# A change to a kernel

A Trainium2 kernel in raw Bass. Each change is traced through the code before it is run; then its result is given, and at the end why.

## The inputs

From the reference program:

~~~python
D_MODEL = 1024
BATCH = 1
SEQ = 256
DEPTH = 1
EPS = 1e-6
ROPE_THETA = 10000.0
Q_BLOCK = 128
A_HEADS = 8
A_HEAD_DIM = 64
A_WIDTH = A_HEADS * A_HEAD_DIM
MOBA_BLOCK = 256
MOBA_TOPK = 3
B_HEADS = 8
B_NOPE = 64
B_ROPE = 32
B_QK = B_NOPE + B_ROPE
B_V = 64
B_Q_RANK = 384
B_KV_RANK = 256
B_WIDTH = B_HEADS * B_V
D_FF = 4 * D_MODEL
IN_SPLITS = (A_WIDTH, A_WIDTH, A_WIDTH, B_Q_RANK, B_KV_RANK, B_ROPE, D_MODEL, D_MODEL)
IN_WIDTH = sum(IN_SPLITS)
kernel_name = "hybrid_gated_moba_mla_block"
_drawn_inputs = setup_inputs
def setup_inputs(seed: int = 0) -> dict:
    key = jax.random.key(seed)
    ks = jax.random.split(key, 15)
    def dense(k, fan_in, shape):
        return jax.random.normal(k, shape, jnp.float32) * fan_in ** -0.5
    def gain(k, shape):
        return 1.0 + 0.02 * jax.random.normal(k, shape, jnp.float32)
    return {
        "x": jax.random.normal(ks[0], (BATCH, SEQ, D_MODEL), jnp.float32),
        "g_mix": gain(ks[1], (DEPTH, D_MODEL)),
        "w_in": dense(ks[2], D_MODEL, (DEPTH, D_MODEL, IN_WIDTH)),
        "b_gate": 0.02 * jax.random.normal(ks[3], (DEPTH, 2, D_MODEL), jnp.float32),
        "g_cq": gain(ks[4], (DEPTH, B_Q_RANK)),
        "w_q_up": dense(ks[5], B_Q_RANK, (DEPTH, B_Q_RANK, B_HEADS * B_QK)),
        "g_ckv": gain(ks[6], (DEPTH, B_KV_RANK)),
        "w_kv_up": dense(ks[7], B_KV_RANK, (DEPTH, B_KV_RANK, B_HEADS * (B_NOPE + B_V))),
        "w_o_a": dense(ks[8], A_WIDTH, (DEPTH, A_WIDTH, D_MODEL)),
        "w_o_b": dense(ks[9], B_WIDTH, (DEPTH, B_WIDTH, D_MODEL)),
        "w_out": dense(ks[10], D_MODEL, (DEPTH, D_MODEL, D_MODEL)),
        "g_mlp": gain(ks[11], (DEPTH, D_MODEL)),
        "w_ff1": dense(ks[12], D_MODEL, (DEPTH, D_MODEL, D_FF)),
        "w_ff2": dense(ks[13], D_FF, (DEPTH, D_FF, D_MODEL)),
        "g_final": gain(ks[14], (D_MODEL,)),
    }
def setup_inputs(seed=0):
    import zlib
    import numpy as np
    out = dict(_drawn_inputs(seed))
    spreads = {}
    factors = {'g_mix': 8.0, 'b_gate': 8.0, 'g_cq': 8.0, 'g_ckv': 8.0, 'g_mlp': 9.054, 'g_final': 8.278}
    for name, (base, spread) in spreads.items():
        noise = np.random.default_rng([zlib.crc32(name.encode()), seed]).standard_normal(out[name].shape)
        drawn = base * np.exp(spread * noise) if base else spread * noise
        out[name] = jnp.asarray(drawn.astype(out[name].dtype))
    for name, factor in factors.items():
        out[name] = (out[name] * factor).astype(out[name].dtype)
    return out
~~~

## The kernel

This version passes the check below. Parts that the changes do not touch are left out, as marked.

~~~python
from contextlib import ExitStack
import numpy as np
import concourse.bass as bass
from concourse import mybir
F32 = mybir.dt.float32
F32R = mybir.dt.float32r
BF16 = mybir.dt.bfloat16
ALU = mybir.AluOpType
ACT = mybir.ActivationFunctionType
AX_X = mybir.AxisListType.X
P = 128
SEQ, D = 256, 1024
TT = SEQ // P
KT = D // P
A_HEADS, A_DIM = 8, 64
A_WIDTH = A_HEADS * A_DIM
B_HEADS, B_NOPE, B_ROPE, B_V = 8, 64, 32, 64
B_QK = B_NOPE + B_ROPE
Q_RANK, KV_RANK = 384, 256
D_FF = 4 * D
EPS = 1e-6
# ... lines 22 to 25 left out
ROOT_D = float(D) ** 0.5
QUART = 256
HALF = 512
# ... lines 29 to 34 left out
NGATE = 2 * D // HALF
# ... lines 36 to 39 left out
SLOTS = 4
SLOT_W = 2048
# ... lines 42 to 61 left out
S_BANK = 4
# ... lines 63 to 65 left out
QK_BANK = (7, 4, 5, 6)
# ... lines 67 to 70 left out
X_PARTS = ((0, 0, KT), (1, 0, 4), (1, 4, KT))
# ... lines 72 to 74 left out
X_BANK = {(0, 0): 4, (0, 1): 5, (0, 2): 2, (0, 3): 3, (1, 0): 4, (1, 1): 5, (1, 2): 3, (1, 3): 3}
X_COL = {(1, 3): P}
BOTH_BANK = {4: 6, 5: 7, 6: 2, 7: 2}
BOTH_READY = {4: 1, 5: 2, 6: 4, 7: 4}
ROW_BANK = (2, 3, 0, 1)
U_BANK = 4
# ... lines 81 to 94 left out
def hybrid_block(nc, x, g_mix, w_in, b_gate, g_cq, w_q_up, g_ckv, w_kv_up, w_o_a, w_o_b, w_out,
# ... lines 96 to 104 left out
    with ExitStack() as ctx:
        def sb(name, shape, dt):
            return ctx.enter_context(nc.sbuf_tensor(name, shape, dt))
        def sem(name):
            return ctx.enter_context(nc.semaphore(name))
        raw = sb("raw", [P, SLOTS, SLOT_W], F32)
        whi = sb("whi", [P, SLOTS, SLOT_W], F32R)
        wlo = sb("wlo", [P, SLOTS, SLOT_W], F32R)
        xs = sb("xs", [P, TT, D], F32)
# ... lines 114 to 119 left out
        prob = sb("prob", [P, 4, HALF], F32)
# ... lines 121 to 132 left out
        ssq = sb("ssq", [P, 15], F32)
        var = sb("var", [P, 12], F32)
# ... lines 135 to 138 left out
        with ExitStack() as mixer:
            gates = mixer.enter_context(nc.sbuf_tensor("gates", [P, TT, 2 * D], F32))
            v_a = mixer.enter_context(nc.sbuf_tensor("v_a", [P, TT, A_WIDTH], F32))
            v_b = mixer.enter_context(nc.sbuf_tensor("v_b", [P, TT, B_HEADS * B_V], F32))
            qkT_a = mixer.enter_context(nc.sbuf_tensor("qkT_a", [P, 2, 4, SEQ], F32))
        t3_raw = sb("t3_raw", [P, 2, HALF], F32)
        t24_raw = sb("t24_raw", [P, 2, HALF], F32)
        t_hi = sb("t_hi", [P, 2, 3 * HALF], F32R)
        t_lo = sb("t_lo", [P, 2, 3 * HALF], F32R)
        ps = ctx.enter_context(nc.psum_tensor("ps", [P, 8, HALF], F32))
        N_MIX, N_CQ, N_CKV, N_MLP, N_FIN = 0, 2, 4, 6, 8
        R_QA, R_QB = 10, 12
        SSQ_MLP, SSQ_FIN = 6, 10
        cq_rows = gates[:, 1, 0:TT * Q_RANK].rearrange("p (t n) -> p t n", t=TT)
        ckv_rows = gates[:, 1, TT * Q_RANK:TT * (Q_RANK + KV_RANK)].rearrange("p (t n) -> p t n", t=TT)
        g_mlp_row = qkT_b[:, 1, 0:4, :].rearrange("p a b -> p (a b)")
        g_fin_row = qkT_b[:, 1, 4:8, :].rearrange("p a b -> p (a b)")
        oT_hi = lat_hi[:, :, :].rearrange("p (path k) s -> p path k s", path=2)
        oT_lo = lat_lo[:, :, :].rearrange("p (path k) s -> p path k s", path=2)
        t3_hi, t3_lo = ([t[:, p, 0:HALF] for p in range(2)] for t in (t_hi, t_lo))
        t24_hi, t24_lo = ([t[:, p, HALF:3 * HALF] for p in range(2)] for t in (t_hi, t_lo))
# ... lines 160 to 165 stand in the diff
        gmix_landed = sem("gmix_landed")
        glat_landed = sem("glat_landed")
        gains_turned = sem("gains_turned")
        gcol_ready = sem("gcol_ready")
        warm_ready = sem("warm_ready")
        tab_landed = sem("tab_landed")
        bias_landed = sem("bias_landed")
        grow_landed = sem("grow_landed")
        k_landed = [sem(f"k_landed{k}") for k in range(3)]
        k_high = [sem(f"k_high{k}") for k in range(2)]
        k_low = sem("k_low")
        even_high = sem("even_high")
        even_low = sem("even_low")
        first_landed = sem("first_landed")
        raw_landed = [sem(f"raw_landed{s}") for s in range(SLOTS)]
        out_stored = sem("out_stored")
        zeroed = sem("zeroed")
        const_ready = sem("const_ready")
# ... lines 184 to 192 left out
        ssq_done = sem("ssq_done")
# ... lines 194 to 237 left out
        uT_lo_done = sem("uT_lo_done")
        ff_done = sem("ff_done")
        w1_hi = sem("w1_hi")
        w1_lo = sem("w1_lo")
        w2_hi = sem("w2_hi")
        w2_lo = sem("w2_lo")
        last_hi = sem("last_hi")
        last_lo = sem("last_lo")
        t3_landed = [sem(f"t3_landed{p}") for p in range(2)]
        t1_summed = [sem(f"t1_summed{p}") for p in range(2)]
        t3_summed = [sem(f"t3_summed{p}") for p in range(2)]
        t_part = sem("t_part")
        t24_ready = sem("t24_ready")
        s_part = sem("s_part")
        left_hi = sem("left_hi")
        left_lo = sem("left_lo")
        rows0_done = sem("rows0_done")
        rows0_read = sem("rows0_read")
# ... lines 256 to 267 stand in the diff
        fin_rows = sem("fin_rows")
        fin_rows_act = sem("fin_rows_act")
        out_stored_act = sem("out_stored_act")
        ACT_READ = {CQ: (lat_rows, 2), CKV: (lat_rows, 4), VA: (act_read, 2), QB0: (rows_act, 2),
                    QB1: (rows_act, 4), KVB0: (rows_act, 6), KVB1: (rows_act, 8)}
        DVE_READ = {CKV: (krope_done, 2), KA: (rows_dve, 2), QA: (rows_dve, 4), QB0: (rows_dve, 6),
                    QB1: (rows_dve, 8)}
        DVE_READ.update({GATE0 + q: (gate_lin, TT * (q + 1)) for q in range(NGATE)})
        def used(u):
            for c in range(CHUNKS):
                first, n, _ = UNITS_OF[c]
                if first <= u < first + n:
                    if u < first + n - 1:
                        return chunk_half, 1 + sum(UNITS_OF[b][1] == 2 for b in range(c))
                    return chunk_done, TT * (c + 1)
            if u < U_OUT:
                return y_done, 4 + u - U_WO + 1
            if u < U_FF:
                return mix_done, 3 + (u - U_OUT) // 2
# ... lines 287 to 313 left out
        def _(sp):
            def load_unit(u):
                s, src = u % SLOTS, unit_source(u)
                dst = raw[:, s, 0:unit_width(u)].rearrange("p (k n) -> p k n", k=src.shape[1])
                if u >= SLOTS:
                    sp.wait_ge(wlo_ready, 2 * (u - SLOTS) + 2)
                sp.dma_start(dst, src).then_inc(raw_landed[s], 16)
            def load_first(u, k0, k1, landed):
                src = unit_source(u)
                dst = raw[:, u, 0:unit_width(u)].rearrange("p (k n) -> p k n", k=src.shape[1])
                sp.dma_start(dst[:, k0:k1, :], src[:, k0:k1, :]).then_inc(landed, 16)
            def load_x(i):
                t, cols = X_PARTS[i][0], slice(X_PARTS[i][1] * P, X_PARTS[i][2] * P)
                sp.dma_start(xs[:, t, cols], x_v[:, t, cols]).then_inc(x_landed[i], 16)
            def ff_slot(j):
                return raw[:, (U_FF + j) % SLOTS, :]
            def load_w1(c, p):
# ... lines 331 to 334 left out
                cols = c * HALF + p * 256
                sp.dma_start(ff_slot(p).rearrange("p (k n) -> p k n", k=KT),
                             w1_v[:, :, cols:cols + 256]).then_inc(raw_landed[(U_FF + p) % SLOTS], 16)
# ... lines 338 to 340 left out
            def load_w2(c, p):
                if c == 1:
                    sp.wait_ge(wlo_ready, 2 * (U_FF + 2 + p) + 2)
                elif c > 1:
# ... lines 345 to 347 left out
                if 1 <= c < FAST:
                    sp.dma_start(t3_raw[:, p, :], w2_rows(c, p)[:, 0, HALF:D]).then_inc(t3_landed[p], 16)
# ... lines 350 to 376 left out
            for n in range(2):
                sp.wait_ge(fin_rows_act, n + 1)
                sp.dma_start(out_v[:, 0, n * HALF:(n + 1) * HALF],
                             final_rows[:, 0, n * HALF:(n + 1) * HALF]).then_inc(out_stored, 16)
            for n in range(2):
                cols = slice(HALF + n * QUART, HALF + (n + 1) * QUART)
                sp.wait_ge(fin_rows, n + 1)
                sp.dma_start(out_v[:, 1, cols], final_rows[:, 1, cols]).then_inc(out_stored, 16)
# ... lines 385 to 387 left out
        def _(pool):
# ... lines 389 to 405 left out
            def inverse_root(src, dst, w, width, rest=EPS):
                pool.tensor_scalar(var[:, dst:dst + w], src, 1.0 / width, rest, ALU.mult,
                                   ALU.add).then_inc(var_done, 1)
                n_var[0] += 1
                pool.wait_ge(var_done, n_var[0])
                pool.tensor_tensor(rstd[:, dst:dst + w], var[:, dst:dst + w], neg_half[:, 0:w],
# ... lines 412 to 414 left out
            def scaled(src, dst, factor):
                pool.tensor_scalar(rstd[:, dst:dst + TT], rstd[:, src:src + TT], factor, None,
                                   ALU.mult).then_inc(rstd_done, 1)
                n_rstd[0] += 1
            pool.wait_ge(ssq_done, 2)
            inverse_root(ssq[:, N_MIX:N_MIX + TT], N_MIX, TT, D)
            scaled(N_MIX, R_QA, SCALE_A)
            pool.wait_ge(ssq_done, 4)
            inverse_root(ssq[:, N_CQ:N_CQ + TT], N_CQ, TT, Q_RANK)
            scaled(N_CQ, R_QB, SCALE_B)
            pool.wait_ge(ssq_done, 6)
            inverse_root(ssq[:, N_CKV:N_CKV + TT], N_CKV, TT, KV_RANK)
# ... lines 427 to 432 left out
            pool.dma_start(g_fin_row, g_final.partition_broadcast(P)).then_inc(grow_landed, 16)
            def sum_blocks(c, p):
# ... lines 435 to 437 left out
                pool.dma_start(raw[:, s, HALF:2 * HALF], rows_of[:, 0, 0:HALF], accum_op=ALU.add)\
                    .then_inc(t1_summed[p], 16)
                pool.wait_ge(t3_landed[p], 16 * c)
                pool.dma_start(t3_raw[:, p, :], rows_of[:, 1, HALF:D], accum_op=ALU.add)\
                    .then_inc(t3_summed[p], 16)
            for t in range(TT):
                first = ssq[:, SSQ_MLP + 2 * t:SSQ_MLP + 2 * t + 1]
                pool.wait_ge(ssq_done, 6 + 2 * t + 1)
                pool.tensor_scalar(var[:, 10:11], first, 1.0 / D, EPS, ALU.mult, ALU.add).then_inc(var_done, 1)
                n_var[0] += 1
                pool.wait_ge(var_done, n_var[0])
                pool.wait_ge(ssq_done, 6 + 2 * t + 2)
                inverse_root(ssq[:, SSQ_MLP + 2 * t + 1:SSQ_MLP + 2 * t + 2], N_MLP + t, 1, D, var[:, 10:11])
            for c in range(1, FAST):
                for p in range(2):
                    sum_blocks(c, p)
            pool.wait_ge(grow_landed, 32)
            pool.tensor_scalar(g_fin_row, g_fin_row, ROOT_D, None, ALU.mult).then_inc(gfin_ready, 1)
            pool.wait_ge(gfin_ready, 1)
            pool.wait_ge(fin_sum, 1)
            pool.tensor_tensor(rstd[:, N_FIN:N_FIN + 1], var[:, N_FIN:N_FIN + 1], neg_half[:, 0:1],
                               ALU.pow).then_inc(fin_rstd, 1)
            pool.wait_ge(fin_res, 3)
# ... lines 461 to 467 stand in the diff
            pool.tensor_tensor(rstd[:, N_FIN + 1:N_FIN + 2], var[:, N_FIN + 1:N_FIN + 2], neg_half[:, 0:1],
                               ALU.pow).then_inc(fin_rstd, 1)
        RSTD_MIX, RSTD_QA, RSTD_CQ, RSTD_QB, RSTD_CKV, RSTD_MLP, RSTD_FIN = 1, 2, 3, 4, 5, 6, 8
        @block.scalar
        def _(act):
            def copy(dst, src, scale=1.0):
                return nc.scalar.activation(dst, src, ACT.Copy, scale=scale)
            def high(u, h):
                s, w = u % SLOTS, unit_width(u) // 2
                if h == 0:
                    act.wait_ge(raw_landed[s], 16 * (u // SLOTS + 1))
                    if u >= SLOTS:
                        act.wait_ge(*used(u - SLOTS))
                copy(whi[:, s, h * w:(h + 1) * w], raw[:, s, h * w:(h + 1) * w]).then_inc(whi_ready, 1)
            def high_unit(u):
                high(u, 0)
                high(u, 1)
            def squares(src, n, col, junk):
                nc.scalar.activation(junk, src, ACT.Square, accum_out=ssq[:, col:col + 1]).then_inc(ssq_done, 1)
# ... lines 487 to 489 left out
            def qkT_copy(e):
                act.wait_ge(qk_turned, e + 1)
                bank = QK_BANK[e % 4]
                src = ps[:, bank, :].rearrange("p (b s) -> p b s", b=4)
                if e < 4:
                    which, t = 1 - e // 2, e % 2
                    copy(qkT_a[:, which, :, t * P:(t + 1) * P], src).then_inc(qkT_ready, 1)
                elif e < 8:
                    c, t = (e - 4) // 2, e % 2
                    copy(qkT_b[0:B_QK, 0, 4 * c:4 * c + 4, t * P:(t + 1) * P],
                         src[0:B_QK, :, :]).then_inc(qkT_ready, 1)
                else:
                    c, t = (e - 8) // 2, e % 2
                    for odd in range(2):
                        m = copy(qkT_b[0:B_NOPE, 1, 4 * c + odd:4 * c + 4:2, t * P:(t + 1) * P],
                                 src[odd * B_NOPE:(odd + 1) * B_NOPE, 0:2, :])
                    m.then_inc(qkT_ready, 1)
            def up_rows(c, t):
                src = chunk(c, t).rearrange("p (h n) -> p h n", h=4)
                slot = 2 * ((c - QB0) % 2) + t
                dst = rows[:, slot, 0:4 * B_QK].rearrange("p (h n) -> p h n", h=4)[:, :, 0:B_NOPE]
                if c >= KVB0:
                    dst = rows[:, slot, 0:4 * B_NOPE].rearrange("p (h n) -> p h n", h=4)
# ... lines 513 to 516 left out
                    copy(v_b[:, t, h * B_V:(h + 4) * B_V].rearrange("p (h n) -> p h n", h=4),
                         src[:, :, B_NOPE:B_NOPE + B_V], r)
# ... lines 519 to 522 left out
                copy(dst, src[:, :, 0:B_NOPE], r).then_inc(rows_act, 1)
# ... lines 524 to 541 left out
            def first_high(k):
                w = slice(k * Q_RANK, (k + 1) * Q_RANK)
# ... lines 544 to 551 left out
            def second_high(k):
                w = slice((k - 4) * Q_RANK, (k - 3) * Q_RANK)
# ... lines 554 to 565 left out
            for t in range(TT):
                high_unit(2 + t)
                squares(xs[:, t, :], D, N_MIX + t, rows[:, 2 * t:2 * t + 2, :].rearrange("p a b -> p (a b)"))
# ... lines 569 to 573 left out
            for t in range(TT):
                squares(cq_rows[:, t, :], Q_RANK, N_CQ + t, prob[:, 2 + t, 0:Q_RANK])
# ... lines 576 to 581 left out
            for t in range(TT):
                squares(ckv_rows[:, t, :], KV_RANK, N_CKV + t, prob[:, 2 + t, 0:KV_RANK])
# ... lines 584 to 619 left out
            def exps(g):
# ... lines 621 to 625 left out
                for i, h in enumerate(heads):
                    cols = slice(i * keys, (i + 1) * keys)
                    e = nc.scalar.activation(prob[:, g % 2, cols], ps[:, S_BANK + g % 2, cols], ACT.Exp,
                                             bias=negmax[:, g, i:i + 1],
                                             accum_out=rowsum[:, 2 * path + t, h:h + 1])
# ... lines 631 to 642 left out
            def pT_copy(g):
# ... lines 644 to 646 left out
                copy(prob[:, 2 + g % 2, :], ps[:, T_BANK[g % 2], :]).then_inc(pT_ready, 1)
# ... lines 648 to 682 left out
            def res_squares(i, done, col):
                act.wait_ge(done, i + 1)
                t, n = divmod(i, 2)
                squares(xs[:, t, n * HALF:(n + 1) * HALF], HALF, col + i, prob[:, i, :])
            res_squares(0, res_done, SSQ_MLP)
            res_squares(1, res_done, SSQ_MLP)
# ... lines 689 to 693 left out
            res_squares(2, res_done, SSQ_MLP)
            high(31, 1)
            res_squares(3, res_done, SSQ_MLP)
# ... lines 697 to 699 left out
            def relu(c, p):
                act.wait_ge(u_done, c * 2 + p + 1)
                nc.scalar.activation(prob[:, p, :], ps[:, 4 + p, :], ACT.Relu).then_inc(u_act, 1)
# ... lines 703 to 728 left out
            def relu_square(c, p):
                act.wait_ge(u_done, c * 2 + p + 1)
                nc.scalar.activation(prob[:, p, :], ps[:, U_BANK, :], ACT.Relu).then_inc(u_act, 1)
                act.wait_ge(u_act, c * 2 + p + 1)
                nc.scalar.activation(rows[:, 2 * p + 1, :], prob[:, p, :], ACT.Square).then_inc(u_sq, 1)
# ... lines 734 to 777 left out
            mlp_chunk(1, first=True)
            with act.Fori(2, FAST - 1) as c:
                mlp_chunk(c)
            mlp_chunk(FAST - 1, last=True)
            u_high(0)
            act.wait_ge(w2_used, 2 * FAST)
            copy(p1_copy, ps[:, P1, :]).then_inc(p1_read, 1)
            high_last(1)
            relu_square(FAST, 1)
            u_high(1)
            def final_act(t, n):
                if t == 0:
                    act.wait_ge(fin_gain, n + 1)
                else:
                    act.wait_ge(fin_scaled, 1)
                act.wait_ge(fin_rstd, t + 1)
                cols = slice(n * HALF, (n + 1) * HALF)
                copy(final_rows[:, t, cols], final_rows[:, t, cols],
                     rstd[:, N_FIN + t:N_FIN + t + 1]).then_inc(fin_rows_act, 1)
# ... lines 797 to 812 stand in the diff
            act.dma_start(out_v[:, 1, 0:HALF], final_rows[:, 1, 0:HALF]).then_inc(out_stored_act, 16)
        @block.vector
        def _(dve):
            def low(u, h):
                s, w = u % SLOTS, unit_width(u) // 2
                dve.wait_ge(whi_ready, 2 * u + h + 1)
                nc.vector.tensor_tensor(wlo[:, s, h * w:(h + 1) * w], raw[:, s, h * w:(h + 1) * w],
                                        whi[:, s, h * w:(h + 1) * w].bitcast(F32),
                                        ALU.subtract).then_inc(wlo_ready, 1)
            def low_unit(u):
                low(u, 0)
                low(u, 1)
            def chunk(c, t):
                dve.wait_ge(chunk_done, TT * c + t + 1)
                return ps[:, 2 * (c % 2) + t, 0:SHAPE[c][0]]
            n_rot = [0]
            def rotate(src, dst, tab, t, r, heads, dim, tmp_a, tmp_b, done, before):
                if before:
                    dve.wait_ge(done, before)
# ... lines 832 to 836 left out
                nc.vector.scalar_tensor_tensor(out=a, in0=src, scalar=r, in1=cos, op0=ALU.mult, op1=ALU.mult)
                nc.vector.scalar_tensor_tensor(out=b[:, :, 0:half], in0=src[:, :, half:dim], scalar=r,
                                               in1=sin[:, :, 0:half], op0=ALU.mult, op1=ALU.mult)
                nc.vector.scalar_tensor_tensor(out=b[:, :, half:dim], in0=src[:, :, 0:half], scalar=r,
                                               in1=sin[:, :, half:dim], op0=ALU.mult,
                                               op1=ALU.mult).then_inc(rope_part, 1)
                n_rot[0] += 1
                dve.wait_ge(rope_part, n_rot[0])
                nc.vector.tensor_tensor(dst, a, b, ALU.add).then_inc(done, 1)
            def rotate_a(c):
                for t in range(TT):
                    src = chunk(c, t).rearrange("p (h n) -> p h n", h=A_HEADS)
                    col = (N_MIX if c == KA else R_QA) + t
                    slot = 2 * (c - KA) + t
                    rotate(src, rows[:, slot, :].rearrange("p (h n) -> p h n", h=A_HEADS), tab_a, t,
                           rstd[:, col:col + 1], A_HEADS, A_DIM, prob[:, 0, :],
                           prob[:, 1, :], rows_dve, slot)
            def rotate_qb(c):
                for t in range(TT):
                    src = chunk(c, t).rearrange("p (h n) -> p h n", h=4)[:, :, B_NOPE:B_QK]
                    slot = 2 * (c - QB0) + t
                    dve.wait_ge(rows_act, slot + 1)
                    dst = rows[:, slot, 0:4 * B_QK].rearrange("p (h n) -> p h n", h=4)[:, :, B_NOPE:B_QK]
                    rotate(src, dst, tab_b, t, rstd[:, R_QB + t:R_QB + t + 1], 4, B_ROPE,
                           prob[:, 0, 0:4 * B_ROPE], prob[:, 1, 0:4 * B_ROPE], rows_dve, 4 + slot)
            nc.vector.memset(warm[:, :], 0.0).then_inc(warm_ready, 1)
            def split_low(k, rows_of, src, hi_done):
                dve.wait_ge(xT_hi_done, hi_done)
                nc.vector.scalar_tensor_tensor(out=xT_lo[:, k, rows_of], in0=src, scalar=gcol[:, k:k + 1],
                                               in1=xT_hi[:, k, rows_of].bitcast(F32),
                                               op0=ALU.mult, op1=ALU.subtract).then_inc(xT_lo_done, 1)
            def x_low(t, k):
                col = X_COL.get((t, k), 0)
                split_low(k, slice(t * P, (t + 1) * P), ps[:, X_BANK[t, k], col:col + P],
                          TURNED.index((t, 3 if t and k == 2 else k)) + 1)
            def x_low_both(k):
                split_low(k, slice(0, SEQ), ps[:, BOTH_BANK[k], k % 2 * SEQ:(k % 2 + 1) * SEQ],
                          len(TURNED) + BOTH_READY[k])
            def first_low(k):
                w = slice(k * Q_RANK, (k + 1) * Q_RANK)
                dve.wait_ge(*(k_high[k], 1) if k < 2 else (whi_ready, k - 1))
                nc.vector.tensor_tensor(wlo[:, 0, w], raw[:, 0, w], whi[:, 0, w].bitcast(F32),
# ... lines 879 to 889 left out
            for k in range(4, KT):
                x_low_both(k)
                w = slice((k - 4) * Q_RANK, (k - 3) * Q_RANK)
                dve.wait_ge(*(even_high, k // 2 - 1) if k % 2 == 0 else (whi_ready, k // 2 + 1))
                nc.vector.tensor_tensor(wlo[:, 1, w], raw[:, 1, w], whi[:, 1, w].bitcast(F32),
# ... lines 895 to 906 left out
            for k in range(5):
                dve.wait_ge(latT_hi, min(k // 2 * 2 + 2, 5))
                nc.vector.scalar_tensor_tensor(out=lat_lo[:, k, :],
# ... lines 910 to 912 left out
                                               op0=ALU.mult, op1=ALU.subtract).then_inc(latT_lo, 1)
# ... lines 914 to 929 left out
            def row_max(g):
                path, t, heads = GROUPS[g]
                keys, n = P * (t + 1), len(heads)
                src = ps[:, S_BANK + g % 2, :].rearrange("p (h k) -> p h k", h=n)
                diag = src[:, :, t * P:keys]
                dve.wait_ge(scored, g // 2 + 1)
                nc.vector.tensor_tensor(diag, diag, bcast(causal[:, :], n), ALU.add).then_inc(masked, 1)
                dve.wait_ge(masked, g + 1)
                nc.vector.tensor_reduce(negmax[:, g, 0:n], src, AX_X, ALU.max, negate=True).then_inc(max_ready, 1)
            def p_scale(g):
                path, t, heads = GROUPS[g]
                keys, n = P * (t + 1), len(heads)
                of = slice(heads[0], heads[-1] + 1, 2)
# ... lines 943 to 946 left out
                p = prob[:, g % 2, :].rearrange("p (h k) -> p h k", h=n)
                nc.vector.tensor_tensor(p, p, r.unsqueeze(2).broadcast_to([P, n, keys]),
                                        ALU.mult).then_inc(p_scaled, 1)
# ... lines 950 to 956 left out
            def gate_rows(q):
                for t in range(TT):
                    g = gates[:, t, q * HALF:(q + 1) * HALF]
                    nc.vector.scalar_tensor_tensor(out=g, in0=chunk(GATE0 + q, t),
                                                   scalar=rstd[:, N_MIX + t:N_MIX + t + 1], in1=g,
                                                   op0=ALU.mult, op1=ALU.add).then_inc(gate_lin, 1)
# ... lines 963 to 980 left out
            def gated(i):
# ... lines 982 to 984 left out
                for path in range(2):
# ... lines 986 to 988 left out
                    m = nc.vector.scalar_tensor_tensor(out=prob[:, path, :],
                                                       in0=gates[:, t, q * HALF:(q + 1) * HALF],
                                                       scalar=1.0, in1=ps[:, Y_BANK[i] + path, :],
                                                       op0=ALU.add, op1=ALU.mult)
                m.then_inc(m_part, 1)
                dve.wait_ge(m_part, i + 1)
                nc.vector.tensor_tensor(rows[:, i, :], prob[:, 0, :], prob[:, 1, :], ALU.add)\
                    .then_inc(m_rows, 1)
            def turned_low(j, hi_done, ready, t, half, scale):
                dve.wait_ge(hi_done, j + 1)
                nc.vector.scalar_tensor_tensor(out=xT_lo[:, 4 * half:4 * half + 4, t * P:(t + 1) * P],
# ... lines 1000 to 1002 left out
                                               op0=ALU.mult, op1=ALU.subtract).then_inc(ready, 1)
# ... lines 1004 to 1016 left out
            def residual(i, done, ready):
                t, n = divmod(i, 2)
                dve.wait_ge(done, i + 1)
                xr = xs[:, t, n * HALF:(n + 1) * HALF]
                nc.vector.tensor_tensor(xr, ps[:, ROW_BANK[i], :], xr, ALU.add).then_inc(ready, 1)
            def h_norm(t):
# ... lines 1023 to 1026 left out
                for n in range(2):
                    cols = slice(n * HALF, (n + 1) * HALF)
                    nc.vector.scalar_tensor_tensor(out=rows[:, 2 * t + n, :], in0=xs[:, t, cols],
                                                   scalar=rstd[:, N_MLP + t:N_MLP + t + 1],
                                                   in1=g_mlp_row[:, cols], op0=ALU.mult, op1=ALU.mult)\
                        .then_inc(h_rows, 1)
            residual(0, mix_done, res_done)
            residual(1, mix_done, res_done)
            dve.wait_ge(res_done, 2)
            h_norm(0)
            residual(2, mix_done, res_done)
# ... lines 1038 to 1042 left out
            residual(3, mix_done, res_done)
# ... lines 1044 to 1050 left out
            def low_w1(c, p, halves=(0, 1)):
                s, w = (U_FF + p) % SLOTS, SLOT_W // 2
                for h in halves:
                    dve.wait_ge(w1_hi, c * 4 + 2 * p + h - 3)
                    nc.vector.tensor_tensor(wlo[:, s, h * w:(h + 1) * w], raw[:, s, h * w:(h + 1) * w],
                                            whi[:, s, h * w:(h + 1) * w].bitcast(F32),
                                            ALU.subtract).then_inc(w1_lo, 1)
            def block_sums(c, p, first=False):
# ... lines 1059 to 1064 left out
                nc.vector.tensor_tensor(t2, b12, b22, ALU.add).then_inc(t_part, 1)
                dve.wait_ge(t_part, c * 2 + p - 1)
                nc.vector.tensor_tensor(t4, t2, b21, ALU.add).then_inc(t24_ready, 1)
            def low_blocks(c, p, n):
                s, w = (U_FF + 2 + p) % SLOTS, SLOT_W // 2
                dve.wait_ge(w2_hi, n + 1)
                nc.vector.tensor_tensor(wlo[:, s, w:], raw[:, s, w:], whi[:, s, w:].bitcast(F32),
                                        ALU.subtract).then_inc(w2_lo, 1)
                dve.wait_ge(w2_hi, n + 2)
                nc.vector.tensor_tensor(wlo[:, s, 0:w], raw[:, s, 0:w], whi[:, s, 0:w].bitcast(F32),
# ... lines 1075 to 1085 left out
            def low_last(p):
                s, w = (U_FF + 2 + p) % SLOTS, SLOT_W // 2
                for h in range(2):
                    dve.wait_ge(last_hi, 2 * p + h + 1)
                    nc.vector.tensor_tensor(wlo[:, s, h * w:(h + 1) * w], raw[:, s, h * w:(h + 1) * w],
                                            whi[:, s, h * w:(h + 1) * w].bitcast(F32),
                                            ALU.subtract).then_inc(last_lo, 1)
            def left_sums(c, p):
# ... lines 1094 to 1099 left out
                nc.vector.tensor_tensor(r[:, S2, :], r[:, S1, :], r[:, A11, :], ALU.add).then_inc(s_part, 1)
# ... lines 1101 to 1110 left out
            def add_rows0(t):
# ... lines 1112 to 1115 left out
                for n in range(2):
                    xr = xs[:, t, n * HALF:(n + 1) * HALF]
                    nc.vector.tensor_tensor(xr, ps[:, ROW_BANK[2 * t + n], :], xr, ALU.add).then_inc(rows0_read, 1)
            def combine_banks():
                c11, c12, c21, c22 = (xs[:, t, n * HALF:(n + 1) * HALF] for t in range(TT) for n in range(2))
                dve.wait_ge(w2_used, 2 * FAST)
                dve.wait_ge(rows0_read, 4)
                nc.vector.tensor_tensor(c11, ps[:, P2, :], c11, ALU.add).then_inc(bank_read, 1)
# ... lines 1124 to 1126 left out
                nc.vector.scalar_tensor_tensor(out=q_sum, in0=ps[:, P5, :], scalar=-1.0, in1=v_sum, op0=ALU.mult,
                                               op1=ALU.add).then_inc(bank_read, 1)
                nc.vector.scalar_tensor_tensor(out=c12, in0=ps[:, P3, :], scalar=-1.0, in1=c12, op0=ALU.mult,
                                               op1=ALU.add).then_inc(bank_read, 1)
                nc.vector.tensor_tensor(c21, ps[:, P4, :], c21, ALU.add).then_inc(bank_read, 1)
                dve.wait_ge(bank_read, 5)
                nc.vector.tensor_tensor(c21, ps[:, P7, :], c21, ALU.add).then_inc(bank_read, 1)
                nc.vector.scalar_tensor_tensor(out=c22, in0=ps[:, P7, :], scalar=-1.0, in1=c22, op0=ALU.mult,
                                               op1=ALU.add).then_inc(bank_read, 1)
            def combine_rows():
                c11, c12, c21, c22 = (xs[:, t, n * HALF:(n + 1) * HALF] for t in range(TT) for n in range(2))
                dve.wait_ge(bank_read, 7)
                nc.vector.tensor_tensor(c11, c11, p1_copy, ALU.add).then_inc(comb_part, 1)
                nc.vector.tensor_tensor(c12, c12, q_sum, ALU.add).then_inc(comb_part, 1)
                nc.vector.tensor_tensor(c21, c21, v_sum, ALU.subtract).then_inc(comb_part, 1)
                nc.vector.tensor_tensor(c22, c22, q_sum, ALU.add).then_inc(comb_part, 1)
                dve.wait_ge(comb_part, 4)
            def square(c, p):
                dve.wait_ge(u_act, c * 2 + p + 1)
                nc.vector.scalar_tensor_tensor(out=prob[:, 2 + p, :], in0=ps[:, 4 + p, :], scalar=0.0,
                                               in1=prob[:, p, :], op0=ALU.max, op1=ALU.mult)\
# ... lines 1148 to 1181 left out
            u_rows_low(1)
            low_w1(1, 1)
            block_sums(1, 0, first=True)
            low_sums(0, 0)
            low_blocks(1, 0, 2)
            add_rows0(0)
            mlp_chunk(1, first=True)
            with dve.Fori(2, FAST - 1) as c:
                mlp_chunk(c)
            mlp_chunk(FAST - 1, last=True)
            u_low(0)
            combine_banks()
            low_last(1)
            u_low(1)
            combine_rows()
            def gain(n):
                cols = slice(n * HALF, (n + 1) * HALF)
                dve.wait_ge(fin_res, n + 1)
                nc.vector.tensor_tensor(final_rows[:, 0, cols], xs[:, 0, cols], g_fin_row[:, cols],
                                        ALU.mult).then_inc(fin_gain, 1)
            dve.wait_ge(gfin_ready, 1)
            residual(0, ff_done, fin_res)
            gain(0)
            residual(1, ff_done, fin_res)
            gain(1)
            dve.wait_ge(ssq_done, 12)
# ... lines 1208 to 1235 stand in the diff
                m.then_inc(done, 1)
            def blocks(ap, w=P):
                return [ap[:, b * w:(b + 1) * w] for b in range(4)]
            def proj(c, k, row_blocks=range(TT)):
                first, n, kts = UNITS_OF[c]
                w, kn = SHAPE[c]
                u = first + k // kts
                if u == 0:
                    pe.wait_ge(k_low if k < 2 else wlo_ready, k % 2 + 1)
                elif u == 1:
                    pe.wait_ge(*(even_low, k // 2 - 1) if k % 2 == 0 else (wlo_ready, k // 2 + 1))
                elif k % kts == 0:
                    pe.wait_ge(wlo_ready, 2 * u + (1 if kts % 2 == 0 else 2))
                elif kts % 2 == 0 and k % kts == kts // 2:
                    pe.wait_ge(wlo_ready, 2 * u + 2)
                if k == 0 and c - 2 in ACT_READ:
                    pe.wait_ge(*ACT_READ[c - 2])
                if k == 0 and c - 2 in DVE_READ:
                    pe.wait_ge(*DVE_READ[c - 2])
                up = QB0 <= c <= KVB1
                a_hi, a_lo, k0 = (lat_hi, lat_lo, 0 if c < KVB0 else 3) if up else (xT_hi, xT_lo, 0)
                for t in row_blocks:
                    m = product(ps[:, 2 * (c % 2) + t, 0:w],
                                a_hi[:, k0 + k, t * P:(t + 1) * P], a_lo[:, k0 + k, t * P:(t + 1) * P],
                                whi[:, u % SLOTS, k % kts * w:(k % kts + 1) * w],
                                wlo[:, u % SLOTS, k % kts * w:(k % kts + 1) * w],
# ... lines 1262 to 1269 left out
            def turn_qk(e):
# ... lines 1271 to 1280 left out
                elif e >= 4:
# ... lines 1282 to 1292 left out
            def keep_busy(n, bank=0):
                for _ in range(n):
                    nc.tensor.matmul(ps[:, bank, 0:P], warm[:, :], warm[:, :], start=True, stop=True)
            keep_busy(WARM_UP[0])
            def turn_x(t, k):
                if k < 4:
                    bank, col = X_BANK[t, k], X_COL.get((t, k), 0)
                else:
                    bank, col = BOTH_BANK[k], k % 2 * SEQ + t * P
                return nc.tensor.transpose(ps[:, bank, col:col + P], xs[:, t, k * P:(k + 1) * P], ident[:, :])
# ... lines 1303 to 1314 left out
            def first_part(k):
                w = slice(k * Q_RANK, (k + 1) * Q_RANK)
                return ps[:, 0, 0:Q_RANK], xT_hi[:, k, 0:P], xT_lo[:, k, 0:P], whi[:, 0, w], wlo[:, 0, w]
            def highs(k):
                dst, a_hi, _, b_hi, _ = first_part(k)
                pe.wait_ge(xT_hi_done, TURNED.index((0, k)) + 1)
                pe.wait_ge(*(k_high[k], 1) if k < 2 else (whi_ready, k - 1))
                nc.tensor.matmul(dst, a_hi, b_hi, start=(k == 0), stop=False)
            def x_lows(k):
                dst, _, a_lo, b_hi, _ = first_part(k)
                pe.wait_ge(xT_lo_done, TURNED.index((0, k)) + 1)
                nc.tensor.matmul(dst, a_lo, b_hi, start=False, stop=False)
            def w_lows(k):
                dst, a_hi, _, _, b_lo = first_part(k)
                pe.wait_ge(*(k_low, k + 1) if k < 2 else (wlo_ready, k - 1))
                nc.tensor.matmul(dst, a_hi, b_lo, start=False, stop=False)
# ... lines 1331 to 1388 left out
            def scores(pair):
# ... lines 1390 to 1398 left out
                for i, h in enumerate(heads):
                    dst = ps[:, S_BANK + i % 2, i // 2 * keys:(i // 2 + 1) * keys]
# ... lines 1401 to 1405 left out
                    m = nc.tensor.matmul(dst, q[:, t * P:(t + 1) * P], k[:, 0:keys], start=True, stop=True)
                m.then_inc(scored, 1)
            def turn_p(g):
# ... lines 1409 to 1411 left out
                elif g % 2 == 0:
                    pe.wait_ge(pT_ready, g - 1)
                turn(T_BANK[g % 2], blocks(prob[:, g % 2, :]), P, p_turned)
            def values(pair):
# ... lines 1416 to 1424 left out
                for i in range(len(GROUPS[2 * pair][2])):
                    for kb in range(t + 1):
                        for g in (2 * pair, 2 * pair + 1):
                            h, b = GROUPS[g][2][i], i * (t + 1) + kb
                            m = nc.tensor.matmul(ps[h % 2 * 64:h % 2 * 64 + 64, O_BANK, h // 2 * P:(h // 2 + 1) * P],
                                                 v[:, kb, h * 64:(h + 1) * 64],
                                                 prob[:, 2 + g % 2, b * P:(b + 1) * P],
# ... lines 1432 to 1446 left out
            def mixer_out(i):
                t, n = divmod(i, 2)
                for path in range(2):
# ... lines 1450 to 1452 left out
                    if path == 0:
# ... lines 1454 to 1456 left out
                        elif i == 1:
# ... lines 1458 to 1460 left out
                    for k in range(4):
                        m = product(ps[:, Y_BANK[i] + path, :], oT_hi[:, path, k, t * P:(t + 1) * P],
                                    oT_lo[:, path, k, t * P:(t + 1) * P],
                                    whi[:, u % SLOTS, k * HALF:(k + 1) * HALF],
                                    wlo[:, u % SLOTS, k * HALF:(k + 1) * HALF], k == 0, k == 3)
# ... lines 1466 to 1471 left out
            def out_proj(i, k0, k1):
                t, n = divmod(i, 2)
                for k in range(k0, k1):
# ... lines 1475 to 1477 left out
                    m = product(ps[:, ROW_BANK[i], :], xT_hi[:, k, t * P:(t + 1) * P], xT_lo[:, k, t * P:(t + 1) * P],
                                whi[:, u % SLOTS, k % 4 * HALF:(k % 4 + 1) * HALF],
                                wlo[:, u % SLOTS, k % 4 * HALF:(k % 4 + 1) * HALF], k == 0, k == KT - 1)
# ... lines 1481 to 1504 left out
            def mlp_in(p):
                s = (U_FF + p) % SLOTS
                four = ps[:, U_BANK, :].rearrange("p (b s) -> p b s", b=4)
                for f, dst in enumerate((four[:, 0:4:3, :], four[:, 1:3, :])):
                    for k in range(KT):
                        w = slice(k * 256 + f * P, k * 256 + (f + 1) * P)
                        h_hi, h_lo = (h[:, k, :].rearrange("p (t s) -> p t s", t=TT) for h in (xT_hi, xT_lo))
                        m = product(dst, whi[:, s, w], wlo[:, s, w], h_hi, h_lo, k == 0, k == KT - 1)
                return m
            def mlp_out_rows(t, p):
                s = (U_FF + 2 + p) % SLOTS
                for f in range(2):
                    a = (slice(None), 2 * p + f, slice(t * P, (t + 1) * P))
                    for n in range(2):
                        w = slice(f * D + n * HALF, f * D + (n + 1) * HALF)
                        m = product(ps[:, ROW_BANK[2 * t + n], :], lat_hi[a], lat_lo[a], whi[:, s, w], wlo[:, s, w],
                                    p == 0 and f == 0, p == 1 and f == 1)
                return m
            def mlp_out_last(t, p, n):
# ... lines 1524 to 1543 stand in the diff
                mlp_in(p).then_inc(u_done, 1)
            def mlp_products(c, p, first=False, end=False):
                s = (U_FF + 2 + p) % SLOTS
                pe.wait_ge(left_lo, c * 2 + p - 1)
                pe.wait_ge(w2_lo, c * 8 + 4 * p - 4)
                for bank, a, b in PRODUCTS:
                    if first and bank in ROW_BANK:
                        pe.wait_ge(rows0_read, ROW_BANK.index(bank) + 1)
                    a = slice(a * P, (a + 1) * P)
                    if b < T3:
                        w = slice(b * HALF, (b + 1) * HALF)
                        b_hi, b_lo = whi[:, s, w], wlo[:, s, w]
                    elif b == T3:
                        b_hi, b_lo = t3_hi[p], t3_lo[p]
                    else:
                        w = slice((b - T2) * HALF, (b - T2 + 1) * HALF)
                        b_hi, b_lo = t24_hi[p][:, w], t24_lo[p][:, w]
                    m = product(ps[:, bank, :], left_hi_of[p][:, a], left_lo_of[p][:, a], b_hi, b_lo, first, end)
                m.then_inc(w2_used, 1)
            def mlp_in_rows(t, k0, k1):
                for k in range(k0, k1):
                    s, w = (U_FF + k // 4) % SLOTS, slice(k % 4 * HALF, (k % 4 + 1) * HALF)
                    if t == 0 and k % 2 == 0:
                        pe.wait_ge(wlo_ready, 2 * U_FF + k // 2 + 1)
                    m = product(ps[:, 4 + t, :], xT_hi[:, k, t * P:(t + 1) * P], xT_lo[:, k, t * P:(t + 1) * P],
                                whi[:, s, w], wlo[:, s, w], k == 0, k == KT - 1)
                if k1 == KT:
                    m.then_inc(u_done, 1)
            def turn_u(t):
                pe.wait_ge(u_sq, t + 1)
                turn(6 + t, blocks(prob[:, 2 + t, :]), P, u_turned)
# ... lines 1575 to 1585 left out
            for t in range(TT):
                pe.wait_ge(uT_lo_done, t + 1)
                for p in range(2):
# ... lines 1589 to 1595 left out
                    elif p == 0:
# ... lines 1597 to 1623 left out
_OUTS = [((1, SEQ, D), "float32")]
def kernel(**inputs):
# ... lines 1626 to 1635 left out
    for i, (shape, dtype) in enumerate(_OUTS):
# ... lines 1637 to 1641 left out
~~~

## The check

Each version is built for the chip and then run in the instruction-level simulator with its race detector on. The run must end, and the outputs must be finite and agree with the reference within bounds. A version can fail by a data race, a semaphore race, a deadlock, NaN or inf, wrong values, a read of memory that it has not written, or a refusal by the build. The simulator fills memory that was never written with NaN and refuses most reads of bytes that still belong to an earlier tile.

## Change 1, to the kernel above

~~~diff
--- before.py
+++ after.py
@@ -160,6 +160,7 @@
         left_hi_of = [lat_hi[:, 4 - 4 * p:8 - 4 * p, :].rearrange("p a b -> p (a b)") for p in range(2)]
         left_lo_of = [lat_lo[:, 4 - 4 * p:8 - 4 * p, :].rearrange("p a b -> p (a b)") for p in range(2)]
         left_raw = [rows[:, 2 * p:2 * p + 2, :].rearrange("p a b -> p (a b)") for p in range(2)]
+        tail_bank = ps[:, U_BANK, P:P + QUART]
         p1_copy, v_sum, q_sum = t3_raw[:, 0, :], t3_raw[:, 1, :], t24_raw[:, 0, :]
         final_rows = qkT_b[:, 0, :, :].rearrange("p (t a) b -> p t (a b)", t=TT)
         x_landed = [sem(f"x_landed{i}") for i in range(len(X_PARTS))]
@@ -256,12 +257,13 @@
         p1_read = sem("p1_read")
         bank_read = sem("bank_read")
         comb_part = sem("comb_part")
+        last_part = sem("last_part")
+        pre_added = sem("pre_added")
         fin_res = sem("fin_res")
         fin_scaled = sem("fin_scaled")
         fin_gain = sem("fin_gain")
         fin_sum = sem("fin_sum")
         fin_ssq = sem("fin_ssq")
-        fin_eps = sem("fin_eps")
         fin_rstd = sem("fin_rstd")
         gfin_ready = sem("gfin_ready")
         fin_part = sem("fin_part")
@@ -461,7 +463,7 @@
             pool.tensor_tensor(final_rows[:, 1, 0:HALF], xs[:, 1, 0:HALF], g_fin_row[:, 0:HALF],
                                ALU.mult).then_inc(fin_scaled, 1)
             pool.wait_ge(fin_part, 1)
-            pool.wait_ge(fin_ssq, 1)
+            pool.wait_ge(ssq_done, 14)
             pool.tensor_tensor(var[:, N_FIN + 1:N_FIN + 2], ssq[:, SSQ_FIN + 4:SSQ_FIN + 5], var[:, 11:12],
                                ALU.add).then_inc(fin_sum, 1)
             pool.wait_ge(fin_sum, 2)
@@ -797,16 +799,10 @@
             res_squares(0, fin_res, SSQ_FIN)
             res_squares(1, fin_res, SSQ_FIN)
             final_act(0, 0)
-            res_squares(2, fin_res, SSQ_FIN)
-            act.wait_ge(ssq_done, 13)
-            nc.scalar.activation(var[:, 10:11], ssq[:, SSQ_FIN + 2:SSQ_FIN + 3], ACT.Copy,
-                                 bias=D * EPS).then_inc(fin_eps, 1)
-            act.wait_ge(fin_res, 4)
-            squares(xs[:, 1, HALF:HALF + QUART], QUART, SSQ_FIN + 3, prob[:, 3, 0:QUART])
-            act.wait_ge(fin_eps, 1)
-            act.wait_ge(ssq_done, 14)
-            nc.scalar.activation(var[:, 11:12], ssq[:, SSQ_FIN + 3:SSQ_FIN + 4], ACT.Identity,
-                                 bias=var[:, 10:11]).then_inc(fin_part, 1)
+            act.wait_ge(ff_done, 4)
+            squares(ps[:, ROW_BANK[3], 0:QUART], QUART, SSQ_FIN + 3, prob[:, 3, 0:QUART])
+            act.wait_ge(ff_done, 5)
+            squares(tail_bank, QUART, SSQ_FIN + 4, prob[:, 3, QUART:HALF])
             final_act(0, 1)
             final_act(1, 0)
             act.wait_ge(fin_rows_act, 3)
@@ -1208,28 +1204,32 @@
             nc.vector.scalar_tensor_tensor(out=var[:, N_FIN:N_FIN + 1], in0=ssq[:, SSQ_FIN:SSQ_FIN + 1], scalar=D * EPS,
                                            in1=ssq[:, SSQ_FIN + 1:SSQ_FIN + 2], op0=ALU.add,
                                            op1=ALU.add).then_inc(fin_sum, 1)
+            dve.wait_ge(last_part, 1)
+            for src, dst, cols in ((ps[:, ROW_BANK[3], 0:QUART], ps[:, ROW_BANK[3], 0:QUART], slice(HALF, HALF + QUART)),
+                                   (ps[:, ROW_BANK[3], QUART:HALF], tail_bank, slice(D - QUART, D))):
+                nc.vector.tensor_tensor(dst, src, xs[:, 1, cols], ALU.add).then_inc(pre_added, 1)
             residual(2, ff_done, fin_res)
-            residual(3, ff_done, fin_res)
-            tail = xs[:, 1, D - QUART:D]
-            dve.wait_ge(ff_done, 5)
-            dve.wait_ge(fin_res, 4)
-            nc.vector.tensor_tensor(tail, ps[:, U_BANK, 0:QUART], tail, ALU.add).then_inc(fin_res, 1)
-            dve.wait_ge(fin_res, 5)
-            nc.vector.scalar_tensor_tensor(out=prob[:, 0, 0:QUART], in0=tail, scalar=1.0, in1=tail,
+            dve.wait_ge(fin_res, 3)
+            nc.vector.scalar_tensor_tensor(out=prob[:, 2, :], in0=xs[:, 1, 0:HALF], scalar=1.0, in1=xs[:, 1, 0:HALF],
                                            op0=ALU.mult, op1=ALU.mult,
-                                           accum_out=ssq[:, SSQ_FIN + 4:SSQ_FIN + 5]).then_inc(fin_ssq, 1)
+                                           accum_out=ssq[:, SSQ_FIN + 2:SSQ_FIN + 3]).then_inc(fin_ssq, 1)
+            dve.wait_ge(fin_ssq, 1)
+            dve.wait_ge(ssq_done, 13)
+            nc.vector.scalar_tensor_tensor(out=var[:, 11:12], in0=ssq[:, SSQ_FIN + 2:SSQ_FIN + 3], scalar=D * EPS,
+                                           in1=ssq[:, SSQ_FIN + 3:SSQ_FIN + 4], op0=ALU.add,
+                                           op1=ALU.add).then_inc(fin_part, 1)
             dve.wait_ge(fin_rstd, 2)
-            for n in range(2):
+            for n, src in enumerate((ps[:, ROW_BANK[3], 0:QUART], tail_bank)):
                 cols = slice(HALF + n * QUART, HALF + (n + 1) * QUART)
-                nc.vector.scalar_tensor_tensor(out=final_rows[:, 1, cols], in0=xs[:, 1, cols],
+                nc.vector.scalar_tensor_tensor(out=final_rows[:, 1, cols], in0=src,
                                                scalar=rstd[:, N_FIN + 1:N_FIN + 2], in1=g_fin_row[:, cols],
                                                op0=ALU.mult, op1=ALU.mult).then_inc(fin_rows, 1)
         @block.tensor
         def _(pe):
-            def product(dst, a_hi, a_lo, b_hi, b_lo, start, stop):
-                nc.tensor.matmul(dst, a_hi, b_hi, start=start, stop=False)
-                nc.tensor.matmul(dst, a_hi, b_lo, start=False, stop=False)
-                return nc.tensor.matmul(dst, a_lo, b_hi, start=False, stop=stop)
+            def product(dst, a_hi, a_lo, b_hi, b_lo, start, stop, on_sums=False):
+                nc.tensor.matmul(dst, a_hi, b_hi, start=start, stop=False, skip_group_check=on_sums)
+                nc.tensor.matmul(dst, a_hi, b_lo, start=False, stop=False, skip_group_check=on_sums)
+                return nc.tensor.matmul(dst, a_lo, b_hi, start=False, stop=stop, skip_group_check=on_sums)
             def turn(bank, srcs, width, done):
                 for b, src in enumerate(srcs):
                     m = nc.tensor.transpose(ps[0:width, bank, b * P:(b + 1) * P], src, ident[:, :])
@@ -1524,20 +1524,23 @@
                 s, halves = (U_FF + 2 + p) % SLOTS, p == 1 and t == 1 and n == 1
                 if p == 0:
                     pe.wait_ge(bank_read, 2 * t + n + 1)
+                elif halves:
+                    pe.wait_ge(pre_added, 2)
                 for part in range(1 + halves):
                     for f in range(2):
                         w = slice(f * D + n * HALF, f * D + (n + 1) * HALF)
                         bank, cols = ROW_BANK[2 * t + n], slice(0, HALF)
                         if halves:
                             w = slice(w.start + part * QUART, w.start + (part + 1) * QUART)
-                            bank, cols = (bank, U_BANK)[part], slice(0, QUART)
+                            bank, cols = ((bank, slice(0, QUART)), (U_BANK, slice(P, P + QUART)))[part]
                         b = ((A11, A21), (A12, A22))[f][t]
                         a = slice(b * P, (b + 1) * P)
                         m = product(ps[:, bank, cols], left_hi_of[p][:, a], left_lo_of[p][:, a], whi[:, s, w],
-                                    wlo[:, s, w], f == 0 and (p == 0 or part == 1),
-                                    f == 1 and p == 1)
+                                    wlo[:, s, w], f == 0 and p == 0, f == 1 and (p == 1 or t * n == 1), halves)
                     if p == 1:
                         m.then_inc(ff_done, 1)
+                    elif t * n == 1:
+                        m.then_inc(last_part, 1)
             def mlp_in_unit(c, p):
                 pe.wait_ge(w1_lo, c * 4 + 2 * p - 2)
                 pe.wait_ge(u_act, c * 2 + p)
~~~

### Trace

1. The diff, hunk by hunk.
- Views: `tail_bank = ps[:, U_BANK, P:P + QUART]`, bank 4, columns 128 to 383.
- Semaphores: `last_part` and `pre_added` added, `fin_eps` removed.
- Pool: `fin_ssq, 1` becomes `ssq_done, 14` before `ssq[:, SSQ_FIN + 4]` (column 14) is read.
- ACT: `res_squares(2, ...)`, the EPS copy and the Identity sum go; two squares of PSUM come (bank 1 columns 0:256, and `tail_bank`), into ssq columns 13 and 14.
- DVE: two pre-adds of `xs[:, 1, 512:1024]` into PSUM; `residual(3)` and the tail add go; a square of `xs[:, 1, 0:512]` into ssq column 12; a sum into `var[:, 11:12]`; the final scaling reads PSUM.
- PE: `product` gets `on_sums`; `mlp_out_last` waits `pre_added`, never starts a group in the halves, and increments `last_part`.

2. Arithmetic. Before, columns 512:1024 of token tile 1 were xs plus (p=0 products plus p=1 products). Now after p=0, bank 1 (`ROW_BANK[3]`) holds the p=0 sum. DVE makes bank 1 [0:256] = p0 + xs[512:768] and bank 4 [128:384] = p0[256:512] + xs[768:1024]. Then p=1 adds part 0 to bank 1 [0:256] and part 1 to bank 4 [128:384]. Part 1 has `w.start + 256`, so its columns are 256:512 of the n=1 half, which matches. Same sum, provided every matmul adds rather than overwrites.

3. Does bank 1 add? The Trainium skill (PSUM page) states that VectorE writes leave the written bits alone and a matmul without the first flag adds where the bit is set. For p=0, t=1, n=1, `halves` is False, so the f=0 product starts over `cols` 0:512: bits set on all 512 columns, 128 partitions. Stop is `f == 1 and (p == 1 or t * n == 1)`, true at f=1. For p=1 start is `f == 0 and p == 0`, False throughout. Bank 1 adds.

4. Does bank 4 add? Nothing in the tail starts a group there now. Its last printed PE writer is `mlp_in`: f=0 writes `four[:, 0:4:3, :]` (columns 0:128 and 384:512), f=1 writes `four[:, 1:3, :]` (columns 128:384). The f=1 product at k=0 starts, and a start clears the bits of the whole 2 KiB bank, so blocks 0 and 3 lose theirs. Afterwards exactly columns 128:384 are set, over 128 partitions since `w` is 128 stationary columns. `tail_bank` is exactly that range. At columns 0:256 the first 128 would have been overwritten; the chosen offset avoids it. The bank list of `PRODUCTS` and any later `keep_busy` call are left out; bank 4 carries U between products, so the printed lines show no other start there.

5. Is bank 4 free when DVE writes it? ACT `relu_square(FAST, 1)` reads it, then Square makes rows, then `u_high(1)`. DVE executes `u_low(1)` before `combine_rows()` and the pre-adds. The body of `u_low` is left out, but it forms the remainder of what `u_high(1)` rounds, so it follows that copy, the relu and the `mlp_in(1)` behind `u_done`. Ordered, whatever place `mlp_out_last(1, 0, 1)` has in PE's hidden call order.

6. Is bank 1 free and ready? `dve.wait_ge(last_part, 1)` follows PE's p=0 final matmul, whose semaphore update fires on completion. PE's next touch of bank 1 is the halves case, gated by `elif halves: pe.wait_ge(pre_added, 2)`. Apart from the halves, PE at p=1 uses banks 2, 3, 0. No two engines share a bank. Is xs[:, 1, 512:] final then? `combine_rows` ends with `dve.wait_ge(comb_part, 4)`, so c22 has landed.

7. Deadlock? Before the pre-adds DVE needs ff_done 1 and 2 (p=1, t=0), `ssq_done` 12 (ACT squares of residuals 0 and 1) and last_part. PE supplies those without waiting on pre_added, since only p=1, t=1, n=1 waits for it. Then PE increments ff_done to 4 and 5. ACT's `ff_done, 4` comes after `final_act(0, 0)`, which needs fin_gain 1 and fin_rstd 1, both upstream. DVE's `ssq_done, 13` wait comes after pre_added and residual(2), needing ff_done 3. Pool needs fin_part and ssq_done 14. The chain runs forwards with no cycle.

8. ACT reads of PSUM. After ff_done 4, ACT reads bank 1 [0:256] while PE writes part 1 into bank 4 and DVE may read bank 0 in residual(2): three different banks. After ff_done 5 ACT reads bank 4; DVE touches neither bank until fin_rstd 2. That follows Pool's wait on ssq_done 14, which follows both ACT squares, the second of which follows ff_done 5. So the DVE scaling meets no collision and no unfinished matmul.

9. Counts. ssq_done: 6 early, 4 for the MLP norm, 11 and 12 from residuals, 13 and 14 from the new squares, all on ACT. fin_res now ends at 3; Pool's `fin_res, 3` still holds, and the printed waits for 4 and 5 were removed or not kept. fin_part has one increment, now by DVE; fin_sum reaches 2 as before; last_part has one increment in (1,0,1); pre_added two. fin_eps has no printed user left.

10. Row statistic. Column 12 is the sum over xs[0:512], written by DVE's `accum_out`, followed by `dve.wait_ge(fin_ssq, 1)`. var 11 = (col 12 + D*EPS) + col 13; Pool adds col 14. All 1024 columns are covered once, EPS once. The same-engine read is guarded by the wait, as the VectorE page requires. ssq has 15 columns, so index 14 is in range.

11. Scratch. DVE's junk goes to `prob[:, 2, :]`, which ACT no longer writes in the tail. Earlier users (`square(c, p)`, `turn_u`) belong to the start of the MLP, many handshakes back. ACT writes prob[:, 3] in two disjoint halves. xs[:, 1, 0:512] is read by Pool and DVE together, reads only, after residual(2).

12. Operand legality. Each pre-add has one PSUM input and one SBUF input; fp32 PSUM writes are allowed for VectorE. The final scaling has in0 in PSUM, in1 and the scalar in SBUF. ACT squares read fp32 PSUM into SBUF. GpSimd touches only var and ssq. `skip_group_check=on_sums` covers the halves, where the group was already stopped; the Trainium skill does not say how the builder treats that argument. Outputs stay within one bank.

13. Weighing. No step leaves an open fault on the printed lines. The riskiest access is PE accumulating onto DVE-written data in bank 4: its bits are set there by the f=1 product on `four[:, 1:3, :]`, and the order is closed by `pe.wait_ge(pre_added, 2)`. The remaining doubt lies in hidden PE calls in the tail and in the group check. The forecast is a pass.

Verdict before the run: it passes the check (chance of passing: 85 in 100).

### Result

The version passed the check. It also gave the right result on a Trainium2 chip.

## Why change 1 passed

A near version failed with a data race:

~~~text
PsumBankConflict: PSUM bank conflict (core 0): PE WRITE(ps) and the earlier DVE READ(ps) both use PSUM bank 1, partitions 0-31, and nothing orders them: the earlier instruction is DVE instruction #400 and engine PE is only synchronized with DVE instructions through #399.
Prior Instruction I-1682 : DVE TensorTensor out=[dt.float32@ps_set+2176:[[4096, 128], [1, 256]]] in=[dt.float32@ps_set+768:[[4096, 128], [1, 256]], dt.float32@xs_set+1792:[[2048, 128], [1, 256]]] op=AluOpType.add  update:S[pre_added]++1
[cut]
~~~

From that version to this one (the hunks that bear on the fault; 3 others are left out):

~~~diff
--- before.py
+++ after.py
@@ -1195,7 +1197,4 @@
                                         ALU.mult).then_inc(fin_gain, 1)
             dve.wait_ge(gfin_ready, 1)
-            dve.wait_ge(last_part, 1)
-            nc.vector.tensor_tensor(ps[:, ROW_BANK[2], :], ps[:, ROW_BANK[2], :], xs[:, 1, 0:HALF],
-                                    ALU.add).then_inc(pre_added, 1)
             residual(0, ff_done, fin_res)
             gain(0)
@@ -1206,13 +1205,15 @@
                                            in1=ssq[:, SSQ_FIN + 1:SSQ_FIN + 2], op0=ALU.add,
                                            op1=ALU.add).then_inc(fin_sum, 1)
-            dve.wait_ge(last_part, 2)
-            nc.vector.tensor_tensor(ps[:, ROW_BANK[3], 0:QUART], ps[:, ROW_BANK[3], 0:QUART],
-                                    xs[:, 1, HALF:HALF + QUART], ALU.add).then_inc(pre_added, 1)
-            nc.vector.tensor_tensor(tail_bank, ps[:, ROW_BANK[3], QUART:HALF], xs[:, 1, D - QUART:D],
-                                    ALU.add).then_inc(pre_added, 1)
-            dve.wait_ge(ff_done, 3)
-            nc.vector.tensor_tensor(final_rows[:, 1, 0:HALF], ps[:, ROW_BANK[2], :], g_fin_row[:, 0:HALF],
-                                    ALU.mult).then_inc(fin_scaled, 1)
-            dve.wait_ge(ssq_done, 14)
+            dve.wait_ge(last_part, 1)
+            for src, dst, cols in ((ps[:, ROW_BANK[3], 0:QUART], ps[:, ROW_BANK[3], 0:QUART], slice(HALF, HALF + QUART)),
+                                   (ps[:, ROW_BANK[3], QUART:HALF], tail_bank, slice(D - QUART, D))):
+                nc.vector.tensor_tensor(dst, src, xs[:, 1, cols], ALU.add).then_inc(pre_added, 1)
+            residual(2, ff_done, fin_res)
+            dve.wait_ge(fin_res, 3)
+            nc.vector.scalar_tensor_tensor(out=prob[:, 2, :], in0=xs[:, 1, 0:HALF], scalar=1.0, in1=xs[:, 1, 0:HALF],
+                                           op0=ALU.mult, op1=ALU.mult,
+                                           accum_out=ssq[:, SSQ_FIN + 2:SSQ_FIN + 3]).then_inc(fin_ssq, 1)
+            dve.wait_ge(fin_ssq, 1)
+            dve.wait_ge(ssq_done, 13)
             nc.vector.scalar_tensor_tensor(out=var[:, 11:12], in0=ssq[:, SSQ_FIN + 2:SSQ_FIN + 3], scalar=D * EPS,
                                            in1=ssq[:, SSQ_FIN + 3:SSQ_FIN + 4], op0=ALU.add,
@@ -1524,6 +1525,6 @@
                 if p == 0:
                     pe.wait_ge(bank_read, 2 * t + n + 1)
-                elif t == 1:
-                    pe.wait_ge(pre_added, 1 + n)
+                elif halves:
+                    pe.wait_ge(pre_added, 2)
                 for part in range(1 + halves):
                     for f in range(2):
@@ -1533,13 +1534,11 @@
                             w = slice(w.start + part * QUART, w.start + (part + 1) * QUART)
                             bank, cols = ((bank, slice(0, QUART)), (U_BANK, slice(P, P + QUART)))[part]
-                            if part == 1:
-                                pe.wait_ge(pre_added, 3)
                         b = ((A11, A21), (A12, A22))[f][t]
                         a = slice(b * P, (b + 1) * P)
                         m = product(ps[:, bank, cols], left_hi_of[p][:, a], left_lo_of[p][:, a], whi[:, s, w],
-                                    wlo[:, s, w], f == 0 and p == 0, f == 1 and (p == 1 or t == 1), p == 1 and t == 1)
+                                    wlo[:, s, w], f == 0 and p == 0, f == 1 and (p == 1 or t * n == 1), halves)
                     if p == 1:
                         m.then_inc(ff_done, 1)
-                    elif t == 1:
+                    elif t * n == 1:
                         m.then_inc(last_part, 1)
             def mlp_in_unit(c, p):
~~~

Most fragile is PE's second pass over bank 1 (`ROW_BANK[3]`). The second pre-add writes bank 4 (`tail_bank`) but reads `ps[:, ROW_BANK[3], QUART:HALF]`, so DVE is still in bank 1 after the first pre-add ends. `elif halves: pe.wait_ge(pre_added, 2)` stands before `for part in range(1 + halves)`, and `pre_added` has exactly two increments, one per pre-add, so both have completed before PE writes the bank.

In the near version the bank 0 (`ROW_BANK[2]`) pre-add gave the first increment, the bank 1 columns 0:256 pre-add the second, the `tail_bank` pre-add the third. PE waited `1 + n` = 2 before part 0, and 3 only at `part == 1`. The message names that third add: output offset 2176 = 4*512 + 128, input 768 = 512 + 256 in bank 1, "only synchronized with DVE instructions through #399". PE wrote columns 0:256 and DVE read 256:512. The columns are disjoint, but the skill's PSUM page and the checker both count by bank and quadrant.

The values hold because both targets have their written bits set, on the page's rule that VectorE writes leave them alone: bank 1 by the p=0 group, bank 4 columns 128:384 by the f=1 product of `mlp_in`. The chip run agrees. The near version on a chip: not run.

The trace in hindsight. Step 6 decided the bank 1 order: `pre_added` 2 against two increments. It quotes the right gate but does not say that the add into bank 4 also reads bank 1 columns 256:512, which is why 2 rather than 1 is needed; step 2 gives that source only as p0[256:512]. Step 13 ranked the bank 4 accumulation as riskiest; that access is real and step 4 closes it, while the near version broke at bank 1. No step's conclusion is false, but the clause of step 12 that GpSimd touches only var and ssq holds only for the add behind the changed wait: the printed Pool lines of the tail also use `xs`, `g_fin_row`, `final_rows` and `rstd`, all in SBUF. Step 5 rested on the left-out body of `u_low`, step 4 on left-out PE calls, step 12 on `skip_group_check`. The pass and the chip run settle, for this program, that the bits were set and the builder accepted the argument.

To carry over. When a change lets VectorE write sums into PSUM that PE then accumulates on, count the semaphore against every VectorE instruction that reads or writes the bank, including one that only reads it on the way to another bank, and check that the written bits cover the columns.
